# A change to a kernel

A Trainium2 kernel in Tile. Each change is traced through the code before it is run; then its result is given, and at the end why.

## The inputs

From the reference program:

~~~python
D_MODEL = 1024
BATCH = 1
SEQ = 512
DEPTH = 2
CTX_LEN = 256
GRID_W = 64
N_MIXERS = 3
E_BRANCH = 2 * D_MODEL
MLA_HEADS = D_MODEL // 64
MLA_NOPE = 128
MLA_ROPE = 64
MLA_V = 128
MLA_WIDTH = MLA_HEADS * MLA_V
MLA_Q_RANK = D_MODEL // 4
MLA_KV_RANK = D_MODEL // 8
MLA_SPLITS = (MLA_Q_RANK, MLA_Q_RANK + MLA_KV_RANK, MLA_Q_RANK + MLA_KV_RANK + MLA_ROPE)
MLA_IN = MLA_Q_RANK + MLA_KV_RANK + MLA_ROPE + MLA_WIDTH
ROPE_BASE = 10000.0
Q_BLOCK = 128
S5_GROUP = 16
S5_GROUPS = E_BRANCH // S5_GROUP
S5_STATE = 64
S5_CHUNK = 128
DT_MIN = 0.001
DT_MAX = 0.1
CONV_WIDTH = 31
CONV_PAD = CONV_WIDTH // 2
DEEPNORM_ALPHA = (2.0 * DEPTH) ** 0.25
DEEPNORM_BETA = (8.0 * DEPTH) ** -0.25
NORM_EPS = 1e-6
kernel_name = "hybrid_mla_s5_conformer_dit_block"
~~~

The reference program's inputs, by name, type and shape:

~~~text
x: float32 [1, 512, 1024]
c: float32 [1, 1024]
ctx: float32 [1, 256, 1024]
c_ctx: float32 [1024]
w_mod: float32 [2, 1024, 3072]
b_mod: float32 [2, 3072]
ln_g: float32 [2, 1024]
ln_b: float32 [2, 1024]
mla_w_in: float32 [1, 1024, 2496]
mla_q_norm: float32 [1, 256]
mla_kv_norm: float32 [1, 128]
mla_w_uq: float32 [1, 256, 3072]
mla_w_uk: float32 [1, 128, 16, 128]
mla_w_uv: float32 [1, 128, 16, 128]
mla_w_out: float32 [1, 2048, 1024]
s5_w_in: float32 [1, 1024, 4096]
s5_lam_re: float32 [1, 2, 128, 64]
s5_lam_im: float32 [1, 2, 128, 64]
s5_log_dt: float32 [1, 2, 128]
s5_b_re: float32 [1, 2, 128, 64, 16]
s5_b_im: float32 [1, 2, 128, 64, 16]
s5_c_re: float32 [1, 2, 128, 16, 64]
s5_c_im: float32 [1, 2, 128, 16, 64]
s5_d: float32 [1, 2048]
s5_w_glu: float32 [1, 2048, 4096]
s5_b_glu: float32 [1, 4096]
s5_w_out: float32 [1, 2048, 1024]
cv_w_in: float32 [0, 1024, 6144]
cv_dw: float32 [0, 31, 2048]
cv_dw_b: float32 [0, 2048]
cv_ln_g: float32 [0, 2048]
cv_ln_b: float32 [0, 2048]
cv_w_out: float32 [0, 2048, 1024]
~~~

## The kernel

This version passes the check below. Parts that the changes do not touch are left out, as marked.

~~~python
import itertools
from contextlib import ExitStack
import concourse.bass as bass
import concourse.tile as tile
from concourse import mybir
from concourse._compat import with_exitstack
from concourse.masks import make_identity
F32 = mybir.dt.float32
F32R = mybir.dt.float32r
I32 = mybir.dt.int32
AF = mybir.ActivationFunctionType
ALU = mybir.AluOpType
AX = mybir.AxisListType
PSUM = bass.MemoryType.PSUM
DRAM = bass.MemoryType.DRAM
P = 128
D = 1024
KC = D // P
TL, TC = 512, 256
T = TL + TC
NT = T // P
HEADS = 16
SCALE = 192.0 ** -0.5
ALPHA = 4.0 ** 0.25
EPS = 1e-6
@with_exitstack
def hybrid_mla_s5(ctx, tc, I, O):
    nc = tc.nc
    def mkpool(**k):
        return tc.tile_pool(**k) if k.get("space") == DRAM else tc.tile_pool(reuse_waits="tile", **k)
    pe, dve, act, pool, sp = nc.tensor, nc.vector, nc.scalar, nc.gpsimd, nc.sync
    def f(ap):
        return ap.bitcast(F32)
# ... lines 34 to 37 left out
    ident = const.tile([P, P], F32, name="ident")
    make_identity(nc, ident)
    ones = const.tile([P, P], F32, name="ones")
    dve.memset(ones, 1.0)
    cT = const.tile([P, KC, 2], F32, name="cT")
    sp.dma_start(out=cT, in_=I["cT"])
    sT = const.tile([P, KC, 2], F32, name="sT")
# ... lines 45 to 47 left out
    bmod = const.tile([P, 2, 24], F32, name="bmod")
    pool.dma_start(out=bmod, in_=I["bmod"])
    nrm = const.tile([P, 3], F32, name="nrm")
    pool.dma_start(out=nrm, in_=I["nrm"])
    def split(hi, lo, src):
        return act.copy(hi, src).ins, dve.tensor_sub(lo, src, f(hi)).ins
    def wsplit(wp, src, n=1024):
        raw = wp.tile([P, n], F32, name="wraw", bufs=2)
        sp.dma_start(out=raw, in_=src)
        hi = wp.tile([P, n], F32R, name="whi")
        lo = wp.tile([P, n], F32R, name="wlo")
        split(hi, lo, raw)
        return hi, lo
    def half_split(src, hi, lo):
        act.activation(hi, src, AF.Copy, scale=0.5)
        dve.scalar_tensor_tensor(lo, src, 0.5, f(hi), op0=ALU.mult, op1=ALU.subtract)
        return hi, lo
    def mm3(ps, lh, ll, rh, rl, first, last):
        pe.matmul(ps, lh, rh, start=first, stop=False)
        pe.matmul(ps, lh, rl, start=False, stop=False)
        pe.matmul(ps, ll, rh, start=False, stop=last)
    LC = ((0, TL), (TL, T))
    FIRST = (0, 3, 4)
    modc, gtrow = {}, {}
    def mod_steps(blocks, wt, ps, work, n):
        mps = ps.tile([P, 512], F32, name="modps", bufs=2)
        rows = work.tile([P, 512], F32, name=f"modrow{n}", bufs=1)
        loaded = {}
        def load(kc):
            loaded[kc] = [wt()[:, :512] for _ in blocks]
            for w, (layer, c0) in zip(loaded[kc], blocks):
                sp.dma_start(out=w, in_=I["w_mod"][layer, kc * P:(kc + 1) * P, c0:c0 + 512])
        def step(kc):
            for j, w in enumerate(loaded.pop(kc)):
                pe.matmul(mps[32 * j:32 * j + 2, :], sT[:, kc, :], w, start=(kc == 0), stop=(kc == KC - 1))
            if kc == KC - 1:
                dve.memset(rows, 0.0)
                for j in range(4):
                    act.copy(rows[32 * j:32 * j + 2, :], mps[32 * j:32 * j + 2, :])
        return rows, [(lambda kc=kc: load(kc), lambda kc=kc: step(kc)) for kc in range(KC)]
    def ss_blocks(layer):
        return [(layer, 512 * j) for j in range(4)]
    GT_BLOCKS = [(layer, 2048 + 512 * j) for layer in range(2) for j in range(2)]
    def mod_ss(layer, rows, ps):
        cps = ps.tile([P, 512], F32, name="mm")[:, :32].rearrange("p (b j s) -> p b j s", j=4, s=2)
        sel = ident.rearrange("p (j x) -> p j x", x=32)[:, :, 0:2]
        for b in range(4):
            pe.matmul(cps[:, b, :, :], rows[:, P * b:P * (b + 1)], sel, start=True, stop=True)
        cps = cps.rearrange("p b j s -> p j b s")
        m = const.tile([P, 16, 2], F32, name=f"modc{layer}")
        dve.tensor_tensor(m.rearrange("p (j b) s -> p j b s", b=4), cps,
                          bmod[:, layer, 0:16].rearrange("p (j b) -> p j b", b=4).unsqueeze(3).broadcast_to([P, 4, 4, 2]),
                          op=ALU.add)
        dve.tensor_scalar_add(m[:, 8:16, :], m[:, 8:16, :], 1.0)
        modc[layer] = m
    def mod_gt(rows, work):
        for layer in range(2):
            gtrow[layer] = dram.tile([2, D], F32, name=f"gtd{layer}")
        for j, (layer, c0) in enumerate(GT_BLOCKS):
            q = slice(32 * j, 32 * j + 2)
            c = slice(c0 - 2048, c0 - 1536)
            br = work.tile([P, 512], F32, name="wmod", bufs=2)
            sp.dma_start(out=br[q, :], in_=I["bgt"][layer, c].unsqueeze(0).broadcast_to([2, 512]))
            dve.tensor_add(br[q, :], br[q, :], rows[q, :])
            sp.dma_start(out=gtrow[layer][:, c], in_=br[q, :])
    def newton_rsqrt(y, t, ms):
        act.activation(y, ms, AF.Abs_reciprocal_sqrt)
        dve.tensor_mul(t, y, y)
        dve.tensor_mul(t, t, ms)
        dve.tensor_scalar(t, t, -0.5, 1.5, op0=ALU.mult, op1=ALU.add)
        dve.tensor_mul(y, y, t)
    ws, order = {}, {}
    lo_, up_ = slice(0, 64), slice(64, 128)
    G = []
    GR, NCH = 128, 32
    lamd = dram.tile([P, 5, 3, GR], F32, name="lamd")
    pind = dram.tile([8, GR, 2, P], F32, name="pind")
    pwd = dram.tile([P, 2, 8, GR], F32, name="pwd")
    ccid = dram.tile([P, 3, GR], F32, name="ccid")
    wod = [dram.tile([P, 4, 2, P], F32, name=f"wod{i}") for i in range(NCH)]
    kd = dram.tile([GR, 16, 240], F32, name="kd")
    def s5_params(take, mm):
        def slots(k):
            return take()[:, :k * GR].rearrange("p (s g) -> p s g", g=GR)
        arena = [slots(6) for _ in range(3)]
        n = [0]
        def new():
            n[0] += 1
            return arena[n[0] // 6 % 3][:, n[0] % 6, :]
        def tt(a, b, op):
            o = new()
            dve.tensor_tensor(o, a, b, op=op)
            return o
        def ts(a, s1, op0, s2=None, op1=None):
            o = new()
            if s2 is None:
                dve.tensor_scalar(o, a, s1, None, op0=op0)
            else:
                dve.tensor_scalar(o, a, s1, s2, op0=op0, op1=op1)
            return o
        def stt(a, s, b, op0, op1):
            o = new()
            dve.scalar_tensor_tensor(o, a, s, b, op0=op0, op1=op1)
            return o
        A, S, M = ALU.add, ALU.subtract, ALU.mult
        T1, T2, keep, pk = slots(6), slots(6), slots(6), slots(6)
        def hold(i, a):
            dve.tensor_copy(T1[:, i, :], a)
            return T1[:, i, :]
        MAGIC = 12582912.0
        def rnd(a):
            return ts(a, MAGIC, A, MAGIC, S)
        def exp(x):
            x = ts(x, -104.0, ALU.max, 89.0, ALU.min)
            k = rnd(ts(x, 1.4426950408889634, M))
            r = stt(k, -0.693359375, x, M, A)
            r = stt(k, 2.12194440e-4, r, M, A)
            q = ts(r, 1.0 / 5040.0, M)
            for c in (1.0 / 720.0, 1.0 / 120.0, 1.0 / 24.0, 1.0 / 6.0, 0.5, 1.0):
                q = stt(q, c, r, A, M)
            k = ts(ts(k, 127.0, A, 0.0, ALU.max), 255.0, ALU.min, 8388608.0, M)
            ki = T2[:, 5, :].bitcast(I32)
            dve.tensor_copy(ki, k)
            return stt(q, 1.0, f(ki), A, M)
        def cossin(x):
# ... lines 173 to 195 left out
            return co, so
        def cmul(dr, di, ar, ai, br, bi, t1, t2, eng=dve):
            eng.tensor_tensor(t1, ar, br, op=M)
            eng.tensor_tensor(t2, ai, bi, op=M)
            eng.tensor_tensor(dr, t1, t2, op=S)
            eng.tensor_tensor(t1, ar, bi, op=M)
            eng.tensor_tensor(t2, ai, br, op=M)
            eng.tensor_tensor(di, t1, t2, op=A)
# ... lines 204 to 220 left out
        dve.tensor_tensor(den, den, tt(lim, lim, M), op=A)
# ... lines 222 to 228 left out
        t1, t2 = T1[:, 0, :], T2[:, 0, :]
# ... lines 230 to 267 left out
    def s5_chunk(work, mm, c, pw, cci, half, dcol, eyek):
        gs = slice(4 * c, 4 * c + 4)
        cb = work.tile([P, 4, 2, 32], F32, name="cb", bufs=2)
        sp.dma_start(out=cb, in_=I["CB"][:, gs])
        wo = work.tile([P, 4, 2, P], F32, name="wo", bufs=2)
        t1 = work.tile([P, 4, 8, 16], F32, name="wt1", bufs=1)
        t2 = work.tile([P, 4, 8, 16], F32, name="wt2", bufs=1)
# ... lines 275 to 278 left out
        pool.tensor_tensor(t2, ci, pi, op=ALU.mult)
        pool.tensor_tensor(wr, t1, t2, op=ALU.subtract)
        pool.tensor_tensor(t1, cr, pi, op=ALU.mult)
        pool.tensor_tensor(t2, ci, pr, op=ALU.mult)
        pool.tensor_tensor(wi, t1, t2, op=ALU.add)
        sp.dma_start(out=wod[c], in_=wo)
        b1 = work.tile([P, 4, 2, 16], F32, name="b1", bufs=1)
        b2 = work.tile([P, 4, 2, 16], F32, name="b2", bufs=1)
# ... lines 287 to 291 left out
        dve.tensor_tensor(b1, b1, b2, op=ALU.add)
        bk = work.tile([P, 4, 2, 48], F32, name="bk", bufs=1)
        dve.memset(bk[:, :, :, 32:48], 0.0)
        for d in range(2):
            act.activation(bk[:, :, :, 16 * d:16 * d + 16], b1, AF.Copy, scale=half[:, d:d + 1])
        o = mm(P)
        for r in range(2):
            for q in range(4):
                pe.matmul(o[32 * q:32 * q + 32, :], bk[:, q, r, 0:32], wo[:, q, r, :], start=(r == 0), stop=False)
        for r in range(2):
            for q in range(4):
                pe.matmul(o[32 * q:32 * q + 32, 0:16], bk[:, q, r, 16:48], wo[:, q, r, 112:128],
                          start=False, stop=(r == 1))
        ks = work.tile([P, P], F32, name="ks", bufs=2)
        act.copy(ks, o)
        dve.scalar_tensor_tensor(ks[:, 0:16], eyek, dcol[:, c:c + 1], ks[:, 0:16], op0=ALU.mult, op1=ALU.add)
        for q in range(4):
# ... lines 309 to 313 left out
    def win_load(c, pt, bt):
        gs = slice(4 * c, 4 * c + 4)
        sp.dma_start(out=pt, in_=pind[:, gs].rearrange("i g r x -> i (g r x)").unsqueeze(1).broadcast_to([8, 16, 1024]))
        sp.dma_start(out=bt, in_=I["Bc"][:, gs].rearrange("c g r x -> c (g r x)").unsqueeze(0).broadcast_to([8, 16, 1024]))
    def win_make(eng, pt, bt, t1, t2):
        pr, pi, br, bi = pt[:, :, 0], pt[:, :, 1], bt[:, :, 0], bt[:, :, 1]
        eng.tensor_tensor(t1, pr, br, op=ALU.mult)
        eng.tensor_tensor(t2, pi, bi, op=ALU.mult)
        eng.tensor_tensor(br, pi, br, op=ALU.mult)
        eng.tensor_tensor(bi, pr, bi, op=ALU.mult)
        eng.tensor_tensor(pr, t1, t2, op=ALU.add)
        eng.tensor_tensor(pi, br, bi, op=ALU.subtract)
    loaded = []
    def win_early(tables, scratch, engs, more):
        while stores:
            c, pt = stores.pop()
            wid[c] = dram.tile([P, 4, 2, P], F32, name=f"wid{c}")
            sp.dma_start(out=wid[c], in_=pt)
        this = loaded.pop() if loaded else None
        if early and more:
            loaded.append((early.pop(0), *tables()))
# ... lines 335 to 339 left out
    with ExitStack() as ctx_:
        qkv = ctx_.enter_context(mkpool(name="qkv", bufs=1))
        cs = qkv.tile([P, 2, TL], F32, name="cs")
        K1 = qkv.tile([P, T], F32R, name="K1")
        K2 = qkv.tile([P, T], F32R, name="K2")
        Ch = qkv.tile([P, T], F32R, name="Ch")
        Cl = qkv.tile([P, T], F32R, name="Cl")
        Vh = qkv.tile([P, NT, P], F32R, name="Vh")
        Vl = qkv.tile([P, NT, P], F32R, name="Vl")
        Qh = [qkv.tile([P, T], F32R, name=f"Qh{i}") for i in range(2)]
        Ql = [qkv.tile([P, T], F32R, name=f"Ql{i}") for i in range(2)]
        ls = ctx_.enter_context(mkpool(name="l_s", bufs=1))
        def t768(dtype=F32):
            return ls.tile([P, T], dtype, name="t768", bufs=4)
        def t512():
            return ls.tile([P, 512], F32, name="wmod", bufs=2)
        lmm, lw = [None], [None]
        ropes, hd = {}, {}
        def qp(turn_=itertools.cycle(("modrow0", "modrow1"))):
            return ls.tile([P, 512], F32, name=next(turn_))
        def stack(src, dst0, dst1, sl):
            act.copy(dst0[lo_, sl], src[lo_])
            act.copy(dst1[up_, sl], src[up_])
            dve.tensor_sub(dst0[up_, sl], src[lo_], f(dst0)[lo_, sl])
            dve.tensor_sub(dst1[lo_, sl], src[up_], f(dst1)[up_, sl])
        def rope_steps(hp):
            st = {}
            def load():
                raw = qp()
                sp.dma_start(out=raw, in_=I["uqr"][hp])
                st["w"] = lw[0]("whi"), lw[0]("wlo")
                split(*st["w"], raw)
                ropes[hp] = [(t768(F32R), ls.tile([P, TL], F32R, name=f"xp{e}", bufs=2))
                             for e in range(2)]
            def up(v, a, b):
                wh, wl = st["w"]
                o = lmm[0](b - a)
                for kc in range(2):
                    k = slice((2 * v + kc) * P, (2 * v + kc + 1) * P)
                    mm3(o, wh[:, k], wl[:, k], Qh[kc][:, a:b], Ql[kc][:, a:b], kc == 0, kc == 1)
                return o
            def plain():
                load()
                (f0, _), (f1, _) = ropes[hp]
                o = up(0, 0, TL)
                stack(o, f0, f1, slice(0, TL))
                st["q"] = qp()
                dve.tensor_mul(st["q"], o, cs[:, 0, :])
            def plain_ctx():
                (f0, _), (f1, _) = ropes[hp]
                stack(up(0, TL, T), f0, f1, slice(TL, T))
            def turned():
                (_, p0), (_, p1) = ropes[hp]
                t2 = qp()
                dve.tensor_mul(t2, up(1, 0, TL), cs[:, 1, :])
                dve.tensor_add(st["q"], st["q"], t2)
                stack(st["q"], p0, p1, slice(0, TL))
            return [plain, plain_ctx, turned]
        def abs_steps(h):
            st = hd.setdefault(h, {})
            def fold():
                wa = t512()
                sp.dma_start(out=wa, in_=I["absw"][h])
                st["u"] = ls.tile([P, P], F32R, name="uh", bufs=1), ls.tile([P, P], F32R, name="ul", bufs=1)
                split(*st["u"], wa[:, 384:512])
                st["a"] = ls.tile([P, 2, P], F32R, name="ah", bufs=1), ls.tile([P, 2, P], F32R, name="al", bufs=1)
                o = lmm[0](256).rearrange("p (a b) -> p a b", b=P)
                for i in range(2):
                    pe.matmul(o[:, i, :], wa[:, i * P:(i + 1) * P], wa[:, 256:384], start=True, stop=True)
                split(*st["a"], o)
                st["q"] = [ls.tile([P, T], F32R, name=n) for n in (("qd0", "qd1"), ("ckv", "kr"))[h % 2]]
            def absorb(a, b):
                ah, al = st["a"]
                qh, ql = st["q"]
                o = lmm[0](b - a)
                for kc in range(2):
                    mm3(o, ah[:, kc, :], al[:, kc, :], Qh[kc][:, a:b], Ql[kc][:, a:b], kc == 0, kc == 1)
                split(qh[:, a:b], ql[:, a:b], o)
            return [fold, lambda: absorb(0, TL), lambda: absorb(TL, T)]
        def prep(h):
            s = abs_steps(h)
            if h % 2 == 0:
                r = rope_steps(h // 2)
                return [[s[0], r[0]], [s[1]], [r[1], s[2]], [r[2]], []]
            return [[s[0]], [s[1]], [s[2]], [], []]
        with mkpool(name="in_h", bufs=KC) as hp, mkpool(name="in_w", bufs=3) as wp, \
                mkpool(name="in_p", bufs=6, space=PSUM) as ps:
            work = ls
            def mm(n=512):
                return ps.tile([P, 512], F32, name="mm")[:, :n]
            lmm[0], lw[0] = mm, lambda n: wp.tile([P, 1024], F32R, name=n)[:, :512]
            hh, hl, first = [], [], {}
            modc[0] = const.tile([P, 16, 2], F32, name="modc0")
            sel = work.tile([P, 2, 2], F32, name="sel")
            row1 = work.tile([P, 512], F32, name="modrow1", bufs=1)
# ... lines 435 to 438 left out
            dve.tensor_add(sel, i4[:, 0:2, 0:2], i4[:, 2:4, 0:2])
            wtile = itertools.cycle(["G"] * 16 + ["qd0", "qd1", "ckv", "kr"] + ["G"] * 4)
            def mod_part(q):
                mps = ps.tile([P, 512], F32, name="modps", bufs=2)
                rows = work.tile([P, 512], F32, name="modrow0", bufs=1)[:, :256]
                for k0, k1 in ((0, 3), (3, 6), (6, 8)):
                    ws_ = []
                    for j in range(2):
                        n = next(wtile)
                        w = (gv if n == "G" else work).tile([P, T], F32, name=n)[:, :256 * (k1 - k0)].rearrange("p (k c) -> p k c", c=256)
                        c0 = 1024 * j + 256 * q
                        src = I["w_mod"][0, k0 * P:k1 * P, c0:c0 + 256]
                        sp.dma_start(out=w, in_=src.rearrange("(k p) c -> p k c", p=P))
                        ws_.append(w)
                    for kc in range(k0, k1):
                        for j in range(2):
                            g = 32 * (j + 2 * (kc % 2))
                            pe.matmul(mps[g:g + 32, :256], sTw[:, kc, :], ws_[j][:, kc - k0, :],
                                      start=(kc < 2), stop=(kc >= KC - 2))
                dve.tensor_copy(rows, mps[:, :256])
                cps = mps[:, 256:264].rearrange("p (b j s) -> p b j s", j=2, s=2)
                for b in range(2):
                    pe.matmul(cps[:, b], rows[:, P * b:P * (b + 1)], sel, start=True, stop=True)
                m = modc[0].rearrange("p (j b) s -> p j b s", b=8)[:, :, 2 * q:2 * q + 2]
                bias = bmod[:, 0, 0:16].rearrange("p (j b) -> p j b", b=8)[:, :, 2 * q:2 * q + 2]
# ... lines 464 to 467 left out
            def h_load(kc):
                xt = t768()
                last_x[0] = sp.dma_start(out=xt, in_=I["xT"][:, kc, :]).ins
                return xt
            def h_make(kc, xt):
                for s, (a, b) in enumerate(LC):
                    act.activation(xt[:, a:b], xt[:, a:b], AF.Identity, scale=modc[0][:, 8 + kc, s:s + 1],
                                   bias=modc[0][:, kc, s:s + 1])
                h1 = hp.tile([P, T], F32R, name="hh")
                h2 = hp.tile([P, T], F32R, name="hl")
                dve.tensor_copy(h1, xt)
                dve.tensor_sub(h2, xt, f(h1))
                hh.append(h1)
                hl.append(h2)
            def proj_mm(os, w, kcs, parts):
                wh, wl = w
                for o, (a, b) in zip(os, parts):
                    for kc in kcs:
                        k = slice(kc * P, (kc + 1) * P)
                        mm3(o, wh[:, k], wl[:, k], hh[kc][:, a:b], hl[kc][:, a:b], kc == 0, kc == KC - 1)
            def proj(m, parts=LC):
                if m in first:
                    return first.pop(m)
                w = wsplit(wp, I["win0"][m])
                out = [mm(b - a) for a, b in parts]
                proj_mm(out, w, range(KC), parts)
                return out
# ... lines 495 to 524 left out
            def both(dst, pss):
                for o, (a, b) in zip(pss, LC):
                    act.copy(dst[:, a:b], o)
            ckv = work.tile([P, T], F32, name="ckv", bufs=1)
            kr = work.tile([P, T], F32, name="kr", bufs=1)
# ... lines 530 to 533 left out
            for i in range(2):
                q = work.tile([P, T], F32, name=f"qd{i}", bufs=1)
# ... lines 536 to 542 left out
            def gate_w():
                if len(G) + len(wg) < HEADS:
                    wg.append(wsplit(wp, I["win0"][5 + len(G) + len(wg)]))
            def gate(m):
                w = wg.pop(0)
                G.append(gv.tile([P, T], F32, name="G"))
                gate_w()
                for a, b in LC:
                    o = mm(b - a)
                    proj_mm([o], w, range(KC), [(a, b)])
                    yield 1
                    act.activation(G[m][:, a:b], o, AF.Tanh, scale=0.5)
                    dve.scalar_tensor_tensor(G[m][:, a:b], G[m][:, a:b], 1.0, o, op0=ALU.add, op1=ALU.mult)
            gate_w()
            gate0 = gate(0)
            rms([ckv], [2], 128)
            tmp = t768()[:, :TL]
            dve.tensor_mul(tmp, pss[0], cs[:, 1, :])
            dve.tensor_add(kr[:, 0:TL], kr[:, 0:TL], tmp)
            next(gate0)
            rms(qd, [0, 1], 256)
            act.copy(K1[lo_], kr[lo_])
            act.copy(K2[up_], kr[up_])
            dve.tensor_sub(K2[lo_], kr[lo_], f(K1)[lo_])
            dve.tensor_sub(K1[up_], kr[up_], f(K2)[up_])
            dve.tensor_copy(Ch, ckv)
            dve.tensor_sub(Cl, ckv, f(Ch))
            for j in range(2):
                tp = mm(384)
                for i in range(3):
                    pe.transpose(tp[:, i * P:(i + 1) * P], ckv[:, (3 * j + i) * P:(3 * j + i + 1) * P], ident)
                tp = tp.rearrange("p (a b) -> p a b", b=P)
                split(Vh[:, 3 * j:3 * j + 3, :], Vl[:, 3 * j:3 * j + 3, :], tp)
            for i in range(2):
                dve.tensor_copy(Qh[i], qd[i])
                dve.tensor_sub(Ql[i], qd[i], f(Qh[i]))
            turn_ = itertools.cycle(("qd0", "qd1", "ckv", "kr", "wmod", "wmod", "t768", "t768"))
            def wt():
                n = next(turn_)
                if n == "wmod":
                    return t512()
                return t768() if n == "t768" else work.tile([P, T], F32, name=n, bufs=1)
# ... lines 585 to 587 left out
            ends = {8: lambda: mod_gt(rows1, work), 16: lambda: mod_ss(1, rows2, ps)}
            ready, done = [], itertools.count(1)
            def mod_more():
                n = next(done)
                ends.get(n - 2, lambda: None)()
                if ready:
                    ready.pop()()
                for load, step in itertools.islice(steps, 1):
                    load()
                    ready.append(step)
            par = s5_params(lambda: gv.tile([P, T], F32, name="G"), mm)
            next(par)
            prep0 = dict(zip(range(11, HEADS), prep(0)))
            for m in range(HEADS):
                for _ in gate0 if m == 0 else gate(m):
                    mod_more()
                for fn in prep0.pop(m, ()):
                    fn()
                if m >= 1:
                    next(par, None)
                    next(par, None)
        with mkpool(name="at_s", bufs=2) as work, mkpool(name="at_p", bufs=2, space=PSUM) as ps, \
                mkpool(name="at_sc", bufs=2, space=PSUM) as ps_sc, \
                mkpool(name="at_tr", bufs=2, space=PSUM) as ps_tr:
            def mm(n=512):
                return ps.tile([P, 512], F32, name="mm")[:, :n]
            lmm[0], lw[0] = mm, lambda n: work.tile([P, 512], F32R, name=n, bufs=1)
            units = [(h, u) for h in range(HEADS) for u in range(5)]
            un = [{} for _ in units]
            def score(i):
                h, u = units[i]
                qh, ql = hd[h]["q"]
                xf, xp = ropes[h // 2][h % 2]
                half, kx, kh = (lo_, K2, K1) if h % 2 == 0 else (up_, K1, K2)
                sc = ps_sc.tile([P, 1024], F32, name="sc")
                un[i]["sc"] = sc
                for o, tt, a, b, xr in (((sc[:, 0:TL], u, 0, TL, xp), (sc[:, TL:T], u, TL, T, xf)) if u < 4 else
                                        ((sc[:, 0:TC], 4, TL, T, xf), (sc[:, 512:512 + TC], 5, TL, T, xf))):
                    ts = slice(tt * P, (tt + 1) * P)
                    pe.matmul(o, qh[:, ts], Ch[:, a:b], start=True, stop=False)
                    pe.matmul(o, qh[:, ts], Cl[:, a:b], start=False, stop=False)
                    pe.matmul(o, ql[:, ts], Ch[:, a:b], start=False, stop=False)
                    pe.matmul(o, xr[half, ts], kh[half, a:b], start=False, stop=False)
                    pe.matmul(o, xr[:, ts], kx[:, a:b], start=False, stop=True)
            def softmax(i):
                h, u = units[i]
                sc = un[i]["sc"]
                parts = [(sc[:, 0:T], 0, T)] if u < 4 else [(sc[:, 0:TC], 0, TC), (sc[:, 512:512 + TC], TC, 2 * TC)]
                p = work.tile([P, T], F32, name="p", bufs=2)
                un[i]["p"] = p
                for s, a, b in parts:
                    mx = work.tile([P, 4], F32, name="mx", bufs=6)
                    dve.reduce_max(mx[:, 0:1], s, axis=AX.X)
                    dve.tensor_scalar_mul(mx[:, 1:2], mx[:, 0:1], -SCALE)
                    act.activation(p[:, a:b], s, AF.Exp, bias=mx[:, 1:2], scale=SCALE, accum_out=mx[:, 2:3])
                    dve.reciprocal(mx[:, 3:4], mx[:, 2:3])
                    act.activation(p[:, a:b], p[:, a:b], AF.Copy, scale=mx[:, 3:4])
            def turn(i):
                h, u = units[i]
                p = un[i]["p"]
                if u in (0, 2, 4):
                    un[i]["pt"] = work.tile([P, NT, 256], F32R, name="pth"), work.tile([P, NT, 256], F32R, name="ptl")
                else:
                    un[i]["pt"] = un[i - 1]["pt"]
                pth, ptl = un[i]["pt"]
                if u < 4:
                    es = slice((u % 2) * P, (u % 2 + 1) * P)
                    todo = [([0, 1, 2], slice(0, 3), es), ([3, 4, 5], slice(3, 6), es)]
                else:
                    todo = [([0, 1], slice(0, 2), slice(0, P)), ([2, 3], slice(0, 2), slice(P, 2 * P))]
                for cols, js, es in todo:
                    tp = ps_tr.tile([P, 512], F32, name="tr")[:, :384].rearrange("p (a b) -> p a b", b=P)
                    for n, j in enumerate(cols):
                        pe.transpose(tp[:, n, :], p[:, j * P:(j + 1) * P], ident)
                    split(pth[:, js, es], ptl[:, js, es], tp[:, :len(cols), :])
            def values(i):
                h, u = units[i]
                pth, ptl = un[i]["pt"]
                nk, k0 = (NT, 0) if u < 4 else (2, 4)
                o = mm(256)
                for j in range(nk):
                    mm3(o, Vh[:, k0 + j, :], Vl[:, k0 + j, :], pth[:, j, :], ptl[:, j, :], j == 0, j == nk - 1)
                un[i]["o"] = work.tile([P, 256], F32R, name="oh"), work.tile([P, 256], F32R, name="ol")
                split(*un[i]["o"], o)
            def up_values(i):
                h, u = units[i]
                o = mm(256)
                mm3(o, *hd[h]["u"], *un[i]["o"], True, True)
                v = G[h][:, (u // 2) * 256:(u // 2 + 1) * 256]
                dve.tensor_mul(v, o, v)
                un[i].clear()
            half = work.tile([P, 2], F32, name="half", bufs=1)
            sp.dma_start(out=half, in_=I["half"])
            dcol = work.tile([P, NCH], F32, name="dcol", bufs=1)
            eyek = work.tile([P, 16], F32, name="eyek", bufs=1)
            sp.dma_start(out=dcol, in_=I["dcol"])
            sp.dma_start(out=eyek, in_=I["eyek"])
            pw = work.tile([P, 2, 8, GR], F32, name="pw", bufs=1)
            cci = work.tile([P, 3, GR], F32, name="cci", bufs=1)
            sp.dma_start(out=pw, in_=pwd)
            sp.dma_start(out=cci, in_=ccid)
            LAST = 3 * NCH // 2
            score(0)
            softmax(0)
            for i, (h, u) in enumerate(units + [(HEADS, 0), (HEADS, 0)]):
                if i + 1 < len(units):
                    if u == 0:
                        nxt = prep(h + 1) if h + 1 < HEADS else [[]] * 5
                    score(i + 1)
                if i < len(units):
# ... lines 698 to 709 left out
                if i == len(units) - 8:
                    raw = t512()
                    sp.dma_start(out=raw, in_=I["wout0"][0, :, 0:512])
                    ws[0, 0] = [ls.tile([P, 512], F32R, name=f"xp{e}", bufs=2) for e in range(2)]
                    split(*ws[0, 0], raw)
                    v_first = half_split(G[0], t768(F32R), t768(F32R))
                if i == LAST:
                    btp = work.tile([P, 2, 4, 2, P], F32, name="pw", bufs=1)
                if LAST < i < len(units) - 1 and i % 3 != 0:
                    win_early(lambda: (work.tile([P, 4, 2, P], F32, name="wo", bufs=2), btp[:, len(early) % 2]),
                              lambda: [work.tile([P, 4, P], F32, name=f"wt{k}", bufs=1) for k in (1, 2)], [pool],
                              i < len(units) - 7)
    x1d = dram.tile([TL, D], F32, name="x1d")
    lnc = const.tile([P, 2, KC], F32, name="lnc")
    sp.dma_start(out=lnc, in_=I["lnc"])
    aff = const.tile([P, 2, KC, 2], F32, name="aff")
# ... lines 726 to 730 left out
    def pools(*ps):
        es = ExitStack()
        return es, [es.enter_context(mkpool(**p)) for p in ps]
    def norm_cols(work, st):
        mv = work.tile([P, 5], F32, name="bnmv", bufs=2)
        dve.bn_aggr(mv[:, 0:2], st)
        dve.tensor_scalar_add(mv[:, 2:3], mv[:, 1:2], EPS)
        newton_rsqrt(mv[:, 3:4], mv[:, 4:5], mv[:, 2:3])
        return mv[:, 0:1], mv[:, 3:4]
    ps = ctx.enter_context(mkpool(name="ps", bufs=4, space=PSUM))
    ps2 = [ctx.enter_context(mkpool(name=f"ps2{i}", bufs=1, space=PSUM)) for i in range(2)]
    def bank():
        return ps.tile([P, 512], F32, name="mm")
    def two(i):
        return ps2[i % 2].tile([P, 2, 512], F32, name="mm2")
    def six():
        t = two(0)
        return [bank() for _ in range(4)] + [t[:, 0], t[:, 1]]
    oes, (owp, v2p, ap_, xp) = pools(
        dict(name="o_w", bufs=7), dict(name="o_v2", bufs=8), dict(name="o_a", bufs=NT), dict(name="o_x", bufs=3))
    v1es, (v1p,) = pools(dict(name="o_v1", bufs=8))
    vs = []
    def wload(n, h):
        raw = owp.tile([P, 512], F32, name="wraw", bufs=2)
        sp.dma_start(out=raw, in_=I["wout0"][h, :, 512 * n:512 * (n + 1)])
        wh = owp.tile([P, 512], F32R, name="whi")
        wl = owp.tile([P, 512], F32R, name="wlo")
        order[n, h] = split(wh, wl, raw)
        ws[n, h] = (wh, wl)
    def out_mm(o, tt, h, n):
        ts = slice(tt * P, (tt + 1) * P)
        v = v_first if (h, n) == (0, 0) else vs[h]
        mm3(o, v[0][:, ts], v[1][:, ts], *ws[n, h], h == 0, h == HEADS - 1)
    o = six()
    wl = [(n, h) for n in range(2) for h in range(HEADS)][1:]
    def wahead(n):
        for _ in range(n):
            if wl:
                wload(*wl.pop(0))
    def values_to(n):
        for h in range(len(vs), min(n, HEADS)):
            vp = v1p if h < 8 else v2p
            with ExitStack() as es:
                for ins in order.get((0, h - 0), ()):
                    es.enter_context(tc.issue_after(ins))
                vs.append(half_split(G[h], vp.tile([P, T], F32R, name="vh"), vp.tile([P, T], F32R, name="vl")))
    wahead(2)
    values_to(2)
    def win_c(more=True):
        win_early(lambda: [wcp.tile([P, 4, 2, P], F32, name=n, bufs=3) for n in ("pt", "bt")],
                  lambda: [wcp.tile([P, 4, P], F32, name=f"t{i}") for i in range(2)], [pool, dve], more)
# ... lines 782 to 787 left out
        for tt in range(NT):
# ... lines 789 to 791 left out
    acc = [ap_.tile([P, 512], F32, name="acc") for _ in range(NT)]
    for tt in range(NT):
        act.copy(acc[tt], o[tt])
    def res_load(tt, n):
        c = slice(512 * n, 512 * n + 512)
        if (n, tt // 4) not in gates0:
            g = gates0[n, tt // 4] = xp.tile([P, 512], F32, name="g", bufs=2)
            sp.dma_start(out=g, in_=gtrow[0][tt // 4:tt // 4 + 1, c].broadcast_to([P, 512]))
        x = xp.tile([P, 512], F32, name="x")
        sp.dma_start(out=x, in_=I["xp"][tt * P:(tt + 1) * P, c])
        return x, gates0[n, tt // 4]
# ... lines 803 to 805 left out
    for h in range(HEADS):
# ... lines 807 to 810 left out
        if h < 9:
            if h % 2:
                win_c()
            if 2 <= h < 8:
# ... lines 815 to 818 left out
                bst.append(xp.tile([P, 2, 6], F32, name="bnst", bufs=NT))
# ... lines 820 to 828 left out
    H1 = [p.tile([P, 2, KC, n], F32R, name="h1") for p, n in ((h1p, TL), (h1cp, TC))]
    GLU_ORDER = [(m, k, h) for h in range(2) for m in range(4) for k in (1, 0)]
# ... lines 831 to 835 left out
    def wnext():
        while wsrc and len(wq) < 3:
            raw = wp.tile([P, D], F32, name="wraw", bufs=2)
            wdma[0].dma_start(out=raw, in_=wsrc.pop(0))
            wh = wp.tile([P, D], F32R, name="whi")
            wl = wp.tile([P, D], F32R, name="wlo")
            split(wh, wl, raw)
            wq.append((wh, wl))
        return wq.pop(0)
    def proj1(w, s):
        wh, wl = w
        o = bank()[:, :(TL, TC)[s]]
        for kc in range(KC):
            k = slice(kc * P, (kc + 1) * P)
            mm3(o, wh[:, k], wl[:, k], H1[s][:, 0, kc, :], H1[s][:, 1, kc, :], kc == 0, kc == KC - 1)
        return o
    with mkpool(name="o_s", bufs=1, side="right") as work:
        def norm(tt):
# ... lines 854 to 857 left out
            z = work.tile([P, 512], F32, name="z", bufs=3)
# ... lines 859 to 870 left out
        def modulated(tt, z):
            s = tt // 4
            v = work.tile([P, KC, P], F32, name="v", bufs=2)
# ... lines 874 to 887 left out
        for tt in range(1, NT):
# ... lines 889 to 898 left out
    def win_chunk(c):
        pt = wins[c] = winp.tile([P, 4, 2, P], F32, name="pt", bufs=4)
        if c in wid:
            sp.dma_start(out=pt, in_=wid[c])
            return
        bt = winp.tile([P, 4, 2, P], F32, name="bt", bufs=1)
        win_load(c, pt, bt)
        win_make(pool, pt, bt, *(winp.tile([P, 4, P], F32, name=f"t{i}", bufs=1) for i in range(2)))
    ud = [dram.tile([8, P, 96], F32, name=f"ud{m}") for m in range(16)]
    gd = [dram.tile([P, TL], F32, name=f"gd{m}") for m in range(16)]
    stes, (stp,) = pools(dict(name="st", bufs=4))
    ST = [stp.tile([P, 2, 32, 64], F32, name="st") for _ in range(4)]
    lamt = stp.tile([P, 5, 3, GR], F32, name="lamt", bufs=1)
# ... lines 912 to 914 left out
    def u_tile(m):
        w = w_first.pop(0) if w_first else wnext()
        ol = o_first.pop(0) if o_first else proj1(w, 0)
        oc = proj1(w, 1)
        ub = up.tile([P, 8, 96], F32, name="ub", bufs=1)
        act.copy(ub[:, :, 0:64], ol.rearrange("p (i k) -> p i k", k=64))
        act.copy(ub[:, :, 64:96], oc.rearrange("p (i k) -> p i k", k=32))
        act.dma_start(out=ud[m].rearrange("i p k -> p i k"), in_=ub)
    def u_load(m):
        us[m] = up.tile([P, 8, 96], F32, name="u", bufs=3)
        sp.dma_start(out=us[m], in_=ud[m].rearrange("i (c g) k -> (i c) (g k)", g=8))
    def s_tile(m):
        if m % 2 == 0:
            scs[m // 2] = up.tile([P, 2, 16, 32], F32, name="sc")
        sc = scs[m // 2]
# ... lines 930 to 944 left out
    def lam(l, gs, tail):
        n = gs.stop - gs.start
        a = lamt[:, l, 0, gs].unsqueeze(1)
        b = lamt[:, l, 1:3, gs]
        if tail:
            return a.unsqueeze(3).broadcast_to([P, 2, n, tail]), b.unsqueeze(3).broadcast_to([P, 2, n, tail])
        return a.broadcast_to([P, 2, n]), b
    def tree(k):
        x = scs.pop(k)
        gs = slice(16 * k, 16 * k + 16)
        for l in range(5):
            n = 16 >> l
            a = up.tile([P, 2, 16, n], F32, name=f"tr{l}", bufs=1)
            b = up.tile([P, 2, 16, 16], F32, name="trb", bufs=1)[:, :, :, :n]
# ... lines 959 to 967 left out
    def recur(q, work, eng):
        st = ST[q]
        lr, li = lam(0, slice(32 * q, 32 * q + 32), 0)
        for k in range(63):
            t1 = work.tile([P, 2, 32], F32, name="rt1", bufs=4)
            t2 = work.tile([P, 2, 32], F32, name="rt2", bufs=4)
            eng.tensor_tensor(t1, st[:, :, :, k], lr, op=ALU.mult)
            eng.tensor_tensor(t2, st[:, ::-1, :, k], li, op=ALU.mult)
            eng.tensor_tensor(st[:, :, :, k + 1], st[:, :, :, k + 1], t1, op=ALU.add)
            eng.tensor_tensor(st[:, :, :, k + 1], st[:, :, :, k + 1], t2, op=ALU.add)
            yield
    rec = []
    def pull(n):
        for _ in range(n):
            for r in list(rec):
                if next(r, 0) == 0:
                    rec.remove(r)
# ... lines 985 to 1004 left out
    def gates(n, tile):
        for m in itertools.islice(todo, n):
            o = proj1(wnext(), 0)
            g = tile()[:, :TL]
            act.activation(g, o, AF.Tanh, scale=0.5)
            dve.scalar_tensor_tensor(g, g, 1.0, o, op0=ALU.add, op1=ALU.mult)
            sp.dma_start(out=gd[m], in_=g)
            pull(4)
    todo = iter(range(16))
    def gg():
        return stp.tile([P, TL], F32, name="gg", bufs=1)
# ... lines 1016 to 1021 left out
    def y_load(m):
        if m % 2 == 0:
            toe[m] = toe[m + 1] = ep.tile([P, 16, P], F32, name="toe")
            src = kd.rearrange("g c x -> c g x")
            for i in range(8):
                sp.dma_start(out=toe[m][16 * i:16 * i + 16], in_=src[:, 8 * m:8 * m + 16, 16 * (7 - i):16 * (7 - i) + P])
        wo = [ep.tile([P, 4, 2, P], F32, name="wo", bufs=5) for _ in range(2)]
        for c in range(2):
            sp.dma_start(out=wo[c], in_=wod[2 * m + c])
        u = ep.tile([P, 8, 96], F32, name="u", bufs=3)
        sp.dma_start(out=u, in_=ud[m].rearrange("i (c g) k -> (i c) (g k)", g=8))
        ins[m] = wo, u
    sm, ot = {}, {}
    def states(m):
        sm[m] = ep.tile([P, 2, 8, 64], F32, name="sm")
        src = ST[m // 4][:, :, 8 * (m % 4):8 * (m % 4) + 8, :]
        act.copy(sm[m][lo_], src[lo_])
        act.copy(sm[m][up_], src[up_, :, :, ::-1])
    def y_tile(m):
        wo, u = ins.pop(m)
        t = toe.pop(m)
        st = sm.pop(m)
        o = bank().rearrange("p (g x) -> p g x", x=P)
        for gp in range(4):
            for i in range(3):
                for e in range(2):
                    g = 2 * gp + e
                    lhs = st[:, i - 1, g, :] if i else u[:, g, 0:64]
                    rhs = wo[g // 4][:, g % 4, i - 1, :] if i else t[:, 8 * (m % 2) + g, :]
                    pe.matmul(o[64 * e:64 * e + 64, gp, :], lhs, rhs, start=(i == 0), stop=(i == 2))
        if m % 2 == 0:
            ot[m // 2] = ep.tile([P, 8, 2, 64], F32, name="ot")
        dve.tensor_copy(ot[m // 2][:, :, m % 2, :].rearrange("p j (g c) -> p g j c", c=16),
                        o.rearrange("p g (j c) -> p g j c", c=16))
    V, VV = {}, []
    def gelu(n):
        o = two(0).rearrange("p a (j e k) -> p (a j) e k", e=2, k=64)
        src = ot.pop(n)
        for j in range(8):
            pe.transpose(o[:, j], src[:, j].rearrange("p a x -> p (a x)"), ident)
        for e in range(2):
            y = o[:, :, e, :]
            t = ep.tile([P, 8, 64], F32, name="t", bufs=1)
# ... lines 1065 to 1073 left out
    def glu_mm():
        m, k, h = GLU_ORDER.pop(0)
        wh, wl = wnext()
        if h == 0:
            if m % 4 in (1, 2):
                acc[m, k] = bank()
            elif k:
                t = two(m % 4 == 0)
                acc[m, 1], acc[m, 0] = t[:, 0], t[:, 1]
        for j in range(8):
            c = slice(j * P, (j + 1) * P)
            mm3(acc[m, k], wh[:, c], wl[:, c], *V[8 * h + j], (h, j) == (0, 0), (h, j) == (1, 7))
        return m, k, h
# ... lines 1087 to 1092 left out
    for m in range(16):
# ... lines 1094 to 1099 left out
        if "gggggggggaa.a..a"[m] == "g":
            gates(1, gg)
        elif "gggggggggaa.a..a"[m] == "a":
            glu_mm()
        if m % 4 == 2:
            VV.append(stp.tile([P, 4, 2, TL], F32R, name="st"))
# ... lines 1106 to 1111 left out
    ZZ = [h1p.tile([P, 8, 2, TL], F32R, name="h1"), zp.tile([P, 8, 2, TL], F32R, name="z")]
    bg = const.tile([P, 32], F32, name="bg")
    sp.dma_start(out=bg, in_=I["bglu"])
    dve.tensor_scalar_mul(bg[:, 16:32], bg[:, 16:32], 0.5)
    while GLU_ORDER:
        m, k, h = glu_mm()
        if (k, h) == (0, 1):
            g = work.tile([P, TL], F32, name="g")
            sp.dma_start(out=g, in_=gd[m])
            t = work.tile([P, TL], F32, name="t2")
# ... lines 1122 to 1129 left out
    with mkpool(name="f_s", bufs=1, side="right") as work:
        rows = {}
        for n, src in (("gt", gtrow[1][0:1, :]), ("g0", I["lnr"][0, 0:1, :]), ("b0", I["lnr"][1, 0:1, :]),
                       ("g1", I["lnr"][0, 1:2, :]), ("b1", I["lnr"][1, 1:2, :])):
            if n == "b1":
                rows[n] = stp.tile([P, 5, 3, GR], F32, name="lamt", bufs=1).rearrange("p a b c -> p (a b c)")[:, :D]
            else:
                rows[n] = work.tile([P, D], F32, name=f"row_{n}")
            sp.dma_start(out=rows[n], in_=src.broadcast_to([P, D]))
        def residual(tt):
            x = work.tile([P, D], F32, name="x1", bufs=2)
            sp.dma_start(out=x, in_=x1d[tt * P:(tt + 1) * P, :])
            pool.tensor_tensor(x, x, rows["g0"], op=ALU.mult)
            pool.tensor_tensor(x, x, rows["b0"], op=ALU.add)
            return x
# ... lines 1145 to 1147 left out
        def out_mm1(tt, m, w):
            ts = slice(tt * P, (tt + 1) * P)
            for n in range(2):
                c = slice(512 * n, 512 * n + 512)
                mm3(o[tt][n], Z[m][0][:, ts], Z[m][1][:, ts], w[0][:, c], w[1][:, c], m == 0, m == 15)
        wlast = [stp.tile([P, 2, 2, D], F32R, name="st") for _ in range(4)]
        for m in range(8):
# ... lines 1155 to 1157 left out
            raw = wp.tile([P, D], F32, name="wraw", bufs=2)
            sp.dma_start(out=raw, in_=I["wout1"][8 + m])
            split(wlast[m // 2][:, m % 2, 0], wlast[m // 2][:, m % 2, 1], raw)
        out = O["out"].rearrange("(k i) d -> i k d", i=8)
        for tt in range(4):
# ... lines 1163 to 1165 left out
            z = work.tile([P, D], F32, name="z", bufs=2)
# ... lines 1167 to 1170 left out
            st = work.tile([P, 2, 6], F32, name="bnst", bufs=2)
# ... lines 1172 to 1175 left out
            dve.scalar_tensor_tensor(z, z, r, rows["b1"], op0=ALU.mult, op1=ALU.add)
# ... lines 1177 to 1195 left out
def lay_out(inp):
    import numpy as np
    g = {k: np.asarray(v) for k, v in inp.items()}
    def ptok(a):
        n, d = a.shape
        return a.reshape(n // 8, 8, d).transpose(1, 0, 2).reshape(n, d)
    def cont(a):
        return np.ascontiguousarray(a)
    xp = np.concatenate([ptok(g["x"][0]), ptok(g["ctx"][0])], 0)
    A = {"xp": xp, "xT": cont(xp.T.reshape(KC, P, T).transpose(1, 0, 2))}
# ... lines 1206 to 1209 left out
    def mtiles(w):
        K, M = w.shape
        return w.reshape(K // P, P, M // P, P).transpose(2, 1, 0, 3).reshape(M // P, P, K)
# ... lines 1213 to 1225 left out
    def dp(a):
        return np.moveaxis(a, 2, 1).reshape(P, 128, *a.shape[3:])
# ... lines 1228 to 1233 left out
    half = np.zeros((P, 2), np.float32)
# ... lines 1235 to 1254 left out
def kernel(**inputs):
# ... lines 1256 to 1260 left out
    for name, a in lay_out({k: v for k, v in inputs.items() if not k.startswith("cv_")}).items():
        a = _np.ascontiguousarray(a)
        arrays[f"in_{name}_dram"] = a
        ins[name] = nc.dram_tensor(f"in_{name}_dram", a.shape, mybir.dt.from_np(a.dtype), kind="ExternalInput").ap()
    out = nc.dram_tensor("out_0_dram", (TL, D), F32, kind="ExternalOutput").ap()
# ... lines 1266 to 1270 left out
~~~

## The check

Each version is built for the chip and then run in the instruction-level simulator with its race detector on. The run must end, and the outputs must be finite and agree with the reference within bounds. A version can fail by a data race, a semaphore race, a deadlock, NaN or inf, wrong values, a read of memory that it has not written, or a refusal by the build. The simulator fills memory that was never written with NaN and refuses most reads of bytes that still belong to an earlier tile. Tile gives a tile its slot at its first write; tiles of one tag take their slots in the order in which the code first writes them, while other ready work may be reordered; a deadlock over slots is found when the kernel is built.

## Change 1, to the kernel above

~~~diff
--- before.py
+++ after.py
@@ -355,17 +355,24 @@
             return ls.tile([P, 512], F32, name="wmod", bufs=2)
         lmm, lw = [None], [None]
         ropes, hd = {}, {}
-        def qp(turn_=itertools.cycle(("modrow0", "modrow1"))):
-            return ls.tile([P, 512], F32, name=next(turn_))
+        def qp(i, dtype=F32):
+            return ls.tile([P, 512], dtype, name=f"modrow{i}")
         def stack(src, dst0, dst1, sl):
             act.copy(dst0[lo_, sl], src[lo_])
             act.copy(dst1[up_, sl], src[up_])
             dve.tensor_sub(dst0[up_, sl], src[lo_], f(dst0)[lo_, sl])
             dve.tensor_sub(dst1[lo_, sl], src[up_], f(dst1)[up_, sl])
+        def cross(src, dst0, dst1):
+            act.copy(dst0[up_], src[lo_])
+            act.copy(dst1[lo_], src[up_])
+            t = qp(0, F32R)
+            act.copy(t, src)
+            dve.tensor_sub(dst0[lo_], src[lo_], f(t)[lo_])
+            dve.tensor_sub(dst1[up_], src[up_], f(t)[up_])
         def rope_steps(hp):
             st = {}
             def load():
-                raw = qp()
+                raw = qp(0)
                 sp.dma_start(out=raw, in_=I["uqr"][hp])
                 st["w"] = lw[0]("whi"), lw[0]("wlo")
                 split(*st["w"], raw)
@@ -383,17 +390,17 @@
                 (f0, _), (f1, _) = ropes[hp]
                 o = up(0, 0, TL)
                 stack(o, f0, f1, slice(0, TL))
-                st["q"] = qp()
+                st["q"] = qp(1)
                 dve.tensor_mul(st["q"], o, cs[:, 0, :])
             def plain_ctx():
                 (f0, _), (f1, _) = ropes[hp]
                 stack(up(0, TL, T), f0, f1, slice(TL, T))
             def turned():
                 (_, p0), (_, p1) = ropes[hp]
-                t2 = qp()
+                t2 = qp(0)
                 dve.tensor_mul(t2, up(1, 0, TL), cs[:, 1, :])
                 dve.tensor_add(st["q"], st["q"], t2)
-                stack(st["q"], p0, p1, slice(0, TL))
+                cross(st["q"], p0, p1)
             return [plain, plain_ctx, turned]
         def abs_steps(h):
             st = hd.setdefault(h, {})
@@ -618,17 +625,19 @@
                 h, u = units[i]
                 qh, ql = hd[h]["q"]
                 xf, xp = ropes[h // 2][h % 2]
-                half, kx, kh = (lo_, K2, K1) if h % 2 == 0 else (up_, K1, K2)
+                xs = (lo_, K2, K1), (up_, K1, K2)
                 sc = ps_sc.tile([P, 1024], F32, name="sc")
                 un[i]["sc"] = sc
-                for o, tt, a, b, xr in (((sc[:, 0:TL], u, 0, TL, xp), (sc[:, TL:T], u, TL, T, xf)) if u < 4 else
-                                        ((sc[:, 0:TC], 4, TL, T, xf), (sc[:, 512:512 + TC], 5, TL, T, xf))):
+                parts = (((sc[:, 0:TL], u, 0, TL, xp, xs[1 - h % 2]), (sc[:, TL:T], u, TL, T, xf, xs[h % 2])) if u < 4 else
+                         [(sc[:, 512 * e:512 * e + TC], 4 + e, TL, T, xf, xs[h % 2]) for e in range(2)])
+                for o, tt, a, b, xr, (half, kx, kh) in parts:
+                    pe.matmul(o, xr[half, tt * P:(tt + 1) * P], kh[half, a:b], start=True, stop=False)
+                for o, tt, a, b, xr, (half, kx, kh) in parts:
                     ts = slice(tt * P, (tt + 1) * P)
-                    pe.matmul(o, qh[:, ts], Ch[:, a:b], start=True, stop=False)
+                    pe.matmul(o, xr[:, ts], kx[:, a:b], start=False, stop=False)
+                    pe.matmul(o, qh[:, ts], Ch[:, a:b], start=False, stop=False)
                     pe.matmul(o, qh[:, ts], Cl[:, a:b], start=False, stop=False)
-                    pe.matmul(o, ql[:, ts], Ch[:, a:b], start=False, stop=False)
-                    pe.matmul(o, xr[half, ts], kh[half, a:b], start=False, stop=False)
-                    pe.matmul(o, xr[:, ts], kx[:, a:b], start=False, stop=True)
+                    pe.matmul(o, ql[:, ts], Ch[:, a:b], start=False, stop=True)
             def softmax(i):
                 h, u = units[i]
                 sc = un[i]["sc"]
@@ -1097,9 +1106,9 @@
         pull(4)
         if m < 15:
             states(m + 1)
-        if "gggggggggaa.a..a"[m] == "g":
+        if "gggggggg.g.a.aaa"[m] == "g":
             gates(1, gg)
-        elif "gggggggggaa.a..a"[m] == "a":
+        elif "gggggggg.g.a.aaa"[m] == "a":
             glu_mm()
         if m % 4 == 2:
             VV.append(stp.tile([P, 4, 2, TL], F32R, name="st"))
~~~

### Trace

1. Hunks in the diff's order.
 - `qp` loses its cycling default argument. It now takes an index and a dtype and returns tag `modrow0` or `modrow1` of pool `ls` (bufs=1).
 - New helper `cross(src, dst0, dst1)` writes both halves of two `xp` tiles, using a third `modrow0` tile in F32R.
 - `load`, `plain` and `turned` pick indices 0, 1, 0. `turned` calls `cross` in place of `stack`.
 - `score` reorders its matmuls, moves `start`/`stop`, and chooses `(half, kx, kh)` per part. PSUM tag `sc`, two banks per tile.
 - The schedule string of the sixteen-trip loop changes from `gggggggggaa.a..a` to `gggggggg.g.a.aaa`. It touches `wnext`, PSUM tag `mm`, `two`, tag `gg` and `pull`.

2. `qp` tags. Old sequence over three calls per pair: hp 0 took 0, 1, 0 and hp 1 took 1, 0, 1. The new one takes raw=0, q=1, t2=0, t=0 for every pair. Can a single slot jam?
 - hp 0: `raw` is last read by `split(*st["w"], raw)`. `t2` is first written by `dve.tensor_mul(t2, ...)`, later in the code, and last read by `dve.tensor_add(st["q"], st["q"], t2)`.
 - `t` is first written by `act.copy(t, src)`, which needs `t2` released and `src` final. Both come from that same earlier add. The two `act.copy` calls ahead of it on ScalarE also wait only on that add.
 - `t` is last read by the two subtractions in `cross`. A middle pair (hp 4) and the last (hp 7) load `raw` into slot 0 after them.
 - `modrow1` holds `st["q"]` from `plain` to `cross`, and nothing else in a pair asks for that tag. Every wait points backwards, so there is no slot cycle.

3. Do the modulation rows still hold these tags at the first `load`? `ends` has keys 8 and 16 and fires at `n - 2`, so the last use is at the eighteenth `mod_more`. `gate0` has one yield left, so trip m makes the total 1+2m, and trip 9 reaches 19. `prep0` begins at m=11. The rows' creation is in left-out lines, but hp 0 opens with 0, 1, 0 as before, so the first acquisitions are the same.

4. `cross`, bytes and operands. `xp{e}` is [P, 512] F32R.
 - p0: rows 64–127 come from `act.copy(dst0[up_], src[lo_])`, rows 0–63 from `dve.tensor_sub(dst0[lo_], src[lo_], f(t)[lo_])`.
 - p1: rows 0–63 come from the second copy, rows 64–127 from the second subtraction.
 - `t` is written whole by `act.copy(t, src)`, 128 by 512. So no row of either tile remains unwritten.
 - `f(t)` is the F32R-rounded value, the same rounding the first two copies apply, so high plus residual still makes `src`.
 - The subtractions' inputs both start at partition 0 or both at 64: the same quadrant, so the two-quadrant VectorE hazard described in the Trainium skill's VectorE page does not arise.
 - Is a ScalarE copy from partition 0 to 64 legal? Both starts are multiples of 32 with 64 partitions, and each operand takes its partitions from its own dim 0. The old `stack` made such a shift on VectorE. The Trainium skill does not say that ScalarE forbids it, nor expressly that it permits it, so a small uncertainty remains.

5. Does `score` read the swapped layout properly? K1 holds high in rows 0–63 and residual in 64–127; K2 holds the reverse. Old even head: `xr[lo]` (high) with K1[lo] (high), then the full `xr` with K2 gives high·residual plus residual·high. That already relies on both halves of `kr` carrying the same key.
 - h=0, u=0, part 0: `xs[1]` = (up, K1, K2). p0[up] is high against K2[up] high. Full p0 with K1: rows 0–63 residual·high, rows 64–127 high·residual. Correct.
 - h=0, part 1: `xf`, still made by `stack`, with `xs[0]`, as before.
 - h=15, u=3, part 0: `xs[0]` = (lo, K2, K1). p1[lo] is high against K1[lo] high, and full p1 with K2 gives residual(up)·high(up) plus high(lo)·residual(lo). Correct. Part 1 uses `xs[1]` on `xf`, the old odd choice.
 - u=4: e=0 writes `sc[:, 0:256]` from tile 4, e=1 writes `sc[:, 512:768]` from tile 5, with `xs[h % 2]` and `xf`; the columns equal the removed lines. The same five products appear per part.

6. Accumulation flags. Each part opens with `start=True, stop=False` on the 64-row product and closes with `stop=True` on `ql`·`Ch`. Part 0 is at fp32 columns from 0, part 1 from 512, so each has its own 2 KiB bank. Two open groups therefore never share a zero region. M=128, so `start` covers all four quadrants.

7. PSUM row tiles. For u<4 the two opening products now sit in opposite row groups and may run concurrently; the Trainium skill's PSUM page warns that different row tiles must not write one bank at a time. Here one writes bank 0 and the other bank 1. The third matmul returns to bank 0 with all 128 rows, including the row group the first used, so it cannot run beside it as a separate row tile; the TensorE page also states that matmuls start and complete in program order. For u=4 both openers use the same row group. No collision is reached.

8. Are `xp`, `xf` and `qh` ready when the products move forward? Within a unit the products read the same tiles as before, and Tile orders each of these reads after its writers, which come earlier in the code. `turned` is in list 3 of `prep`, while the next head's first `score` comes at u=4. The lines calling the lists are left out and unaltered. `xp0` is still first written before `xp1`.

9. Schedule string. Old: g at 0–8, a at 9, 10, 12, 15. New: g at 0–7 and 9, a at 11, 13, 14, 15. Both have sixteen characters, nine g and four a. `wsrc.pop(0)` is order-sensitive: the pop order remains nine gates, then four GLU weights, so each product meets its own weight.

10. `gates` also runs `pull(4)`. Is any recurrence short when `states` reads it? `states(m + 1)` precedes the gate within a trip. ST[2] is first read at trip 7: eight loop pulls plus seven gate pulls in either version. ST[3] is first read at trip 11: twelve loop pulls plus nine gate pulls in both. Only trips 8 and 9 differ, and they read ST[2], already complete if it was at trip 7. Where `rec` is filled is left out but unaltered.

11. GLU inputs and banks. The four calls are (0,1,0), (0,0,0), (1,1,0), (1,0,0), all with h=0, reading V[0..7]. Those come from tiles m≤7; calls start later now (11, not 9), so nothing is read earlier. Call 1 takes `two(True)`; `gelu` uses `two(0)`, a separate pool. Bank holds start at m=14 and m=15, where the old ones began at 12 and 15. At m=15 at most two of four `mm` slots are held, leaving two for `y_tile`. `gg` with bufs=1 still gets one gate per trip.

12. Forecast. No fault has been followed to a failure. The riskiest new access is the opposite-layout `xp` read in `score`, closed by `xs[1 - h % 2]` matching `cross`. Next are the partition-shifting ScalarE copies, then the single `modrow0` slot, closed by `dve.tensor_add(st["q"], st["q"], t2)` preceding `act.copy(t, src)`. The version is expected to pass.

Verdict before the run: it passes the check (chance of passing: 88 in 100).

### Result

The version passed the check.

## Why change 1 passed

A near version deadlocked:

~~~text
DeadlockException: Deadlock detected!
Tile uh_2362 (needed by I-2364, InstTensorCopy from kernel.py::53) is waiting for a slot of tag 'uh' (without tag= or offset=, a tile's tag is its name) of pool 'l_s' (bufs=1); all of that tag's slots are held by uh_1973.
Tile wmod_3229 (needed by I-3230, InstDMACopy from kernel.py::409) is waiting for a slot of tag 'wmod' (without tag= or offset=, a tile's tag is its name) of pool 'l_s' (bufs=2); all of that tag's slots are held by wmod_2360, wmod_2767.
[cut]
~~~

From that version to this one:

~~~diff
--- before.py
+++ after.py
@@ -356,6 +356,6 @@
         lmm, lw = [None], [None]
         ropes, hd = {}, {}
-        def qp(turn_=itertools.cycle(("modrow0", "modrow1"))):
-            return ls.tile([P, 512], F32, name=next(turn_))
+        def qp(i, dtype=F32):
+            return ls.tile([P, 512], dtype, name=f"modrow{i}")
         def stack(src, dst0, dst1, sl):
             act.copy(dst0[lo_, sl], src[lo_])
@@ -366,5 +366,5 @@
             act.copy(dst0[up_], src[lo_])
             act.copy(dst1[lo_], src[up_])
-            t = qp()
+            t = qp(0, F32R)
             act.copy(t, src)
             dve.tensor_sub(dst0[lo_], src[lo_], f(t)[lo_])
@@ -373,5 +373,5 @@
             st = {}
             def load():
-                raw = qp()
+                raw = qp(0)
                 sp.dma_start(out=raw, in_=I["uqr"][hp])
                 st["w"] = lw[0]("whi"), lw[0]("wlo")
@@ -391,5 +391,5 @@
                 o = up(0, 0, TL)
                 stack(o, f0, f1, slice(0, TL))
-                st["q"] = qp()
+                st["q"] = qp(1)
                 dve.tensor_mul(st["q"], o, cs[:, 0, :])
             def plain_ctx():
@@ -398,5 +398,5 @@
             def turned():
                 (_, p0), (_, p1) = ropes[hp]
-                t2 = qp()
+                t2 = qp(0)
                 dve.tensor_mul(t2, up(1, 0, TL), cs[:, 1, :])
                 dve.tensor_add(st["q"], st["q"], t2)
~~~

The easiest place to break is a pair's fourth scratch tile, the `t` of `cross`. Counted from the code, a pair takes `raw` from `modrow0`, `st["q"]` from `modrow1`, `t2` from `modrow0`, then `t`. With `t = qp(0, F32R)`, `t` waits only for `t2`, whose last reader is `dve.tensor_add(st["q"], st["q"], t2)`, earlier in the code. The source, `st["q"]`, stays alone in `modrow1`.

The near version's `qp` cycled over the two names. Four calls make 0, 1, 0, 1, so `t` fell on `modrow1`, still held by `st["q"]`. That slot is released only after the tile's last readers, and `act.copy(t, src)` and the two subtractions after it are among them. The copy waits for a slot that only its own completion can free. With three calls a pair in the earlier kernel, the third tile always reused the first's tag, which protected it.

The deciding rule comes from the code: a tile cannot take its only slot while its own first write reads the holder. The printed message names `uh` and `wmod` waiting, not `modrow1`, and is cut; these are likely waits further along. No program resulted, so nothing reached a chip. The F32R type matters too: a plain F32 copy would make the residuals zero (not run).

The trace in hindsight. The forecast was right. Step 2 decided it: `modrow1` holds `st["q"]` and nothing else in a pair asks for that tag.

Step 2 is false in "wait only on that add": the two copies are also the first writes of `xp0` and `xp1` tiles, so from the third pair on they wait for slots of those tags (bufs=2), which earlier heads free. Step 10 is false in "Only trips 8 and 9 differ": gate pulls before `states` differ at trip 9 alone, 9 against 8; at trip 8 both have 8.

Steps 3, 8, 10 and 11 leaned on left-out lines. The pass settles the build's acceptance of the ScalarE copies between partition halves.

To carry over. When a helper that cycles through one-slot tags gains a call, list the tag of every call in a round and check that no tile's first write reads the tile still holding its slot.
